# Regrouping the three-term split matmuls across output tiles in the projection, output, up and down phases

A Trainium2 kernel in raw Bass, reviewed for correctness before it was run.

## The reference

~~~python
import functools
import jax, jax.numpy as jnp
from jax import lax
import numpy as np
D_MODEL = 2048
BATCH = 1
SEQ = 128
DEPTH = 1
DEC_BATCH = 1
DEC_SEQ = 256
PAST_LEN = 128
GRID_W = 64
HEAD_DIM = 64
MIX_W = D_MODEL
A_W = 3 * MIX_W // 8
B_W = MIX_W // 4
C_W = MIX_W - A_W - B_W
HA = A_W // HEAD_DIM
HC = C_W // HEAD_DIM
WIN_R = 8
WIN_C = 16
QBLK_C = WIN_C
KBLK_C = 2 * WIN_C
CONV_K = 31
W_RANK = 64
A_RANK = 64
G_RANK = 128
D_FF = 11 * D_MODEL // 4
N_MOD = 6
Q_BLOCK = 128
SPLIT_SIZES = (A_W, A_W, A_W, B_W, B_W, C_W, C_W, C_W, W_RANK, W_RANK, A_RANK, A_RANK, G_RANK)
IN_COLS = 3 * A_W + 2 * B_W + 3 * C_W + 2 * W_RANK + 2 * A_RANK + G_RANK
ATTN_SCALE = HEAD_DIM ** -0.5
DECAY_SCALE = 0.606531
RMS_EPS = 1e-6
LN_EPS = 1e-5
GN_EPS = 64e-5
L2_EPS = 1e-12
MASK_VALUE = -1e30
kernel_name = 'hybrid_diffusion_natten_conformer_rwkv7_step'
def rmsnorm(x, g):
    x32 = x.astype(jnp.float32)
    y = x32 * lax.rsqrt(jnp.mean(x32 * x32, axis=-1, keepdims=True) + RMS_EPS)
    return (y * g.astype(jnp.float32)).astype(x.dtype)
def ada_modulation(cvec, w_mod, b_mod):
    m = jax.nn.silu(cvec) @ w_mod + b_mod
    return jnp.split(m[:, None, :], N_MOD, axis=-1)
def split_columns(proj):
    cuts, acc = [], 0
    for s in SPLIT_SIZES[:-1]:
        acc += s
        cuts.append(acc)
    return jnp.split(proj, cuts, axis=-1)
def depthwise_conv(x, w, b):
    k = w.shape[0]
    y = lax.conv_general_dilated(x, w[:, None, :].astype(x.dtype), window_strides=(1,),
                                 padding=[((k - 1) // 2, k // 2)],
                                 dimension_numbers=('NWC', 'WIO', 'NWC'),
                                 feature_group_count=x.shape[-1])
    return y + b.astype(x.dtype)
def context_attention(q, k, v):
    bsz, s_len, n_h, d_h = q.shape
    nb = s_len // Q_BLOCK
    qb = jnp.moveaxis(q.reshape(bsz, nb, Q_BLOCK, n_h, d_h), 1, 0)
    def block(qi):
        s = jnp.einsum('bqhd,bkhd->bhqk', qi, k).astype(jnp.float32) * ATTN_SCALE
        p = jax.nn.softmax(s, axis=-1).astype(v.dtype)
        return jnp.einsum('bhqk,bkhd->bqhd', p, v)
    out = lax.map(block, qb)
    return jnp.moveaxis(out, 0, 1).reshape(bsz, s_len, n_h * d_h)
def neighbourhood_attention(q, k, v, ctx_k, ctx_v, rpb):
    bsz, t_len, n_h, d_h = q.shape
    rows = t_len // GRID_W
    kr = min(WIN_R, rows)
    n_cb = GRID_W // QBLK_C
    qg = q.reshape(bsz, rows, GRID_W, n_h, d_h)
    kg = k.reshape(bsz, rows, GRID_W, n_h, d_h)
    vg = v.reshape(bsz, rows, GRID_W, n_h, d_h)
    qcol = np.arange(GRID_W).reshape(n_cb, QBLK_C)
    key_start = np.clip(np.arange(n_cb) * QBLK_C - WIN_C // 2, 0, GRID_W - KBLK_C)
    col_idx = key_start[:, None] + np.arange(KBLK_C)[None, :]
    win_start = np.clip(qcol - WIN_C // 2, 0, GRID_W - WIN_C)
    kcol = col_idx[:, None, :]
    col_valid = (kcol >= win_start[:, :, None]) & (kcol < win_start[:, :, None] + WIN_C)
    col_bias_idx = np.clip(kcol - qcol[:, :, None] + WIN_C - 1, 0, 2 * WIN_C - 2)
    rpb32 = rpb.astype(jnp.float32)
    def row_block(i):
        rs = jnp.clip(i - kr // 2, 0, rows - kr)
        k_blk = lax.dynamic_slice_in_dim(kg, rs, kr, axis=1)[:, :, col_idx]
        v_blk = lax.dynamic_slice_in_dim(vg, rs, kr, axis=1)[:, :, col_idx]
        q_row = lax.dynamic_index_in_dim(qg, i, axis=1, keepdims=False).reshape(bsz, n_cb, QBLK_C, n_h, d_h)
        row_bias_idx = rs + jnp.arange(kr) - i + WIN_R - 1
        bias = rpb32[:, row_bias_idx][:, :, col_bias_idx].transpose(0, 2, 3, 1, 4)
        s_loc = jnp.einsum('bnqhd,brnkhd->bhnqrk', q_row, k_blk).astype(jnp.float32) * ATTN_SCALE + bias[None]
        s_loc = jnp.where(col_valid[:, :, None, :], s_loc, MASK_VALUE)
        s_loc = s_loc.reshape(bsz, n_h, n_cb, QBLK_C, kr * KBLK_C)
        s_ctx = jnp.einsum('bnqhd,bphd->bhnqp', q_row, ctx_k).astype(jnp.float32) * ATTN_SCALE
        p = jax.nn.softmax(jnp.concatenate([s_loc, s_ctx], axis=-1), axis=-1).astype(v.dtype)
        p_loc = p[..., :kr * KBLK_C].reshape(bsz, n_h, n_cb, QBLK_C, kr, KBLK_C)
        p_ctx = p[..., kr * KBLK_C:]
        o = (jnp.einsum('bhnqrk,brnkhd->bnqhd', p_loc, v_blk)
             + jnp.einsum('bhnqp,bphd->bnqhd', p_ctx, ctx_v.astype(v.dtype)))
        return o.reshape(bsz, GRID_W, n_h, d_h)
    out = lax.map(row_block, jnp.arange(rows))
    return jnp.moveaxis(out, 0, 1).reshape(bsz, t_len, n_h * d_h)
def conv_module(glu_a, glu_b, conv_w, conv_b, ln_g, ln_b):
    u = glu_a * jax.nn.sigmoid(glu_b)
    u = depthwise_conv(u, conv_w, conv_b).astype(jnp.float32)
    mu = jnp.mean(u, axis=-1, keepdims=True)
    var = jnp.mean(jnp.square(u - mu), axis=-1, keepdims=True)
    u = (u - mu) * lax.rsqrt(var + LN_EPS) * ln_g.astype(jnp.float32) + ln_b.astype(jnp.float32)
    return jax.nn.silu(u).astype(glu_a.dtype)
def wkv_scan(r, w, k, v, z, b, s0, reverse):
    xs = tuple(jnp.moveaxis(t, 1, 0) for t in (r, w, k, v, z, b))
    def step(s, inp):
        r_t, w_t, k_t, v_t, z_t, b_t = inp
        sz = jnp.einsum('bhvk,bhk->bhv', s, z_t)
        s = s * w_t[:, :, None, :] + sz[..., None] * b_t[:, :, None, :] + v_t[..., None] * k_t[:, :, None, :]
        return s, jnp.einsum('bhvk,bhk->bhv', s, r_t)
    s_final, o = lax.scan(step, s0, xs, reverse=reverse)
    return jnp.moveaxis(o, 0, 1), s_final
def rwkv7_bidirectional(r, k, v, xw_f, xw_b, xa_f, xa_b, xg, lp, s0_f, s0_b):
    f32 = jnp.float32
    bsz, t_len, _ = r.shape
    hd = lambda t: t.astype(f32).reshape(bsz, t_len, HC, HEAD_DIM)
    r_h, k_h, v_h = hd(r), hd(k), hd(v)
    kk = k_h * lp['k_k'].astype(f32).reshape(HC, HEAD_DIM)
    kk = kk * lax.rsqrt(jnp.sum(kk * kk, axis=-1, keepdims=True) + L2_EPS)
    k_a = lp['k_a'].astype(f32).reshape(HC, HEAD_DIM)
    r_k = lp['r_k'].astype(f32)
    def one_direction(xw, xa, d, s0, reverse):
        w = jnp.exp(-DECAY_SCALE * jax.nn.sigmoid(
            lp['w0'][d].astype(f32) + jnp.tanh(xw.astype(f32)) @ lp['w_lora'][d].astype(f32)))
        a = jax.nn.sigmoid(lp['a0'][d].astype(f32) + xa.astype(f32) @ lp['a_lora'][d].astype(f32))
        w, a = hd(w), hd(a)
        k_d = k_h * (1.0 + (a - 1.0) * k_a)
        o, s_fin = wkv_scan(r_h, w, k_d, v_h, -kk, kk * a, s0.astype(f32), reverse)
        bonus = jnp.sum(r_h * k_d * r_k, axis=-1, keepdims=True) * v_h
        return o, bonus, s_fin
    o_f, bonus_f, s_f = one_direction(xw_f, xa_f, 0, s0_f, False)
    o_b, bonus_b, s_b = one_direction(xw_b, xa_b, 1, s0_b, True)
    o = o_f + o_b
    mu = jnp.mean(o, axis=-1, keepdims=True)
    var = jnp.mean(jnp.square(o - mu), axis=-1, keepdims=True)
    o = ((o - mu) * lax.rsqrt(var + GN_EPS)).reshape(bsz, t_len, C_W)
    o = o * lp['ln_g'].astype(f32) + lp['ln_b'].astype(f32) + (bonus_f + bonus_b).reshape(bsz, t_len, C_W)
    g = jax.nn.sigmoid(xg.astype(f32)) @ lp['g_lora'].astype(f32)
    return o * g, s_f, s_b
def conv_ffn(h, w_up, dw_w, dw_b, w_down):
    u, gv = jnp.split(h @ w_up, 2, axis=-1)
    u = depthwise_conv(u, dw_w, dw_b)
    return (jax.nn.silu(u) * gv) @ w_down
def trunk_layer(x, cvec, attend, s0_f, s0_b, lp):
    bsz, t_len, _ = x.shape
    sh1, sc1, g1, sh2, sc2, g2 = ada_modulation(cvec, lp['w_mod'], lp['b_mod'])
    h = rmsnorm(x, lp['n1']) * (1.0 + sc1) + sh1
    (q, k, v, glu_a, glu_b, r, kc, vc, xw_f, xw_b, xa_f, xa_b, xg) = split_columns(h @ lp['w_in'])
    to_heads = lambda t: t.reshape(bsz, t_len, HA, HEAD_DIM)
    k_h, v_h = to_heads(k), to_heads(v)
    y_a = attend(to_heads(q), k_h, v_h)
    y_b = conv_module(glu_a, glu_b, lp['conv_w'], lp['conv_b'], lp['conv_ln_g'], lp['conv_ln_b'])
    y_c, s_f, s_b = rwkv7_bidirectional(r, kc, vc, xw_f, xw_b, xa_f, xa_b, xg, lp, s0_f, s0_b)
    y = jnp.concatenate([y_a.astype(x.dtype), y_b, y_c.astype(x.dtype)], axis=-1) @ lp['w_out']
    x = x + g1 * y
    h2 = rmsnorm(x, lp['n2']) * (1.0 + sc2) + sh2
    x = x + g2 * conv_ffn(h2, lp['w_up'], lp['ffn_conv_w'], lp['ffn_conv_b'], lp['w_down'])
    return x, k_h, v_h, s_f.astype(x.dtype), s_b.astype(x.dtype)
def setup_inputs(seed: int = 0) -> dict:
    key = jax.random.key(seed)
    keys = jax.random.split(key, 40)
    def nrm(i, shape, scale):
        return jax.random.normal(keys[i], shape, jnp.float32) * scale
    L = DEPTH
    return {
        'x_prompt': nrm(0, (BATCH, SEQ, D_MODEL), 1.0),
        'x_sample': nrm(1, (DEC_BATCH, DEC_SEQ, D_MODEL), 1.0),
        'cache_k': nrm(2, (DEC_BATCH, L, PAST_LEN, HA, HEAD_DIM), 1.0),
        'cache_v': nrm(3, (DEC_BATCH, L, PAST_LEN, HA, HEAD_DIM), 1.0),
        'state_fwd': nrm(4, (DEC_BATCH, L, HC, HEAD_DIM, HEAD_DIM), 0.3),
        'state_bwd': nrm(5, (DEC_BATCH, L, HC, HEAD_DIM, HEAD_DIM), 0.3),
        'c': nrm(6, (DEC_BATCH, D_MODEL), 1.0),
        'c_ctx': nrm(7, (D_MODEL,), 1.0),
        'norm1_g': 1.0 + nrm(8, (L, D_MODEL), 0.1),
        'norm2_g': 1.0 + nrm(9, (L, D_MODEL), 0.1),
        'w_mod': nrm(10, (L, D_MODEL, N_MOD * D_MODEL), 0.5 * D_MODEL ** -0.5),
        'b_mod': nrm(11, (L, N_MOD * D_MODEL), 0.01),
        'w_in': nrm(12, (L, D_MODEL, IN_COLS), D_MODEL ** -0.5),
        'w_out': nrm(13, (L, MIX_W, D_MODEL), MIX_W ** -0.5),
        'rpb': nrm(14, (L, HA, 2 * WIN_R - 1, 2 * WIN_C - 1), 0.2),
        'conv_w': nrm(15, (L, CONV_K, B_W), CONV_K ** -0.5),
        'conv_b': nrm(16, (L, B_W), 0.01),
        'conv_ln_g': 1.0 + nrm(17, (L, B_W), 0.1),
        'conv_ln_b': nrm(18, (L, B_W), 0.01),
        'rwkv_w0': nrm(19, (L, 2, C_W), 1.0),
        'rwkv_w_lora': nrm(20, (L, 2, W_RANK, C_W), W_RANK ** -0.5),
        'rwkv_a0': nrm(21, (L, 2, C_W), 0.5),
        'rwkv_a_lora': nrm(22, (L, 2, A_RANK, C_W), A_RANK ** -0.5),
        'rwkv_g_lora': nrm(23, (L, G_RANK, C_W), G_RANK ** -0.5),
        'rwkv_k_k': 1.0 + nrm(24, (L, C_W), 0.1),
        'rwkv_k_a': 1.0 + nrm(25, (L, C_W), 0.1),
        'rwkv_r_k': nrm(26, (L, HC, HEAD_DIM), 0.1),
        'rwkv_ln_g': 1.0 + nrm(27, (L, C_W), 0.1),
        'rwkv_ln_b': nrm(28, (L, C_W), 0.01),
        'w_up': nrm(29, (L, D_MODEL, 2 * D_FF), D_MODEL ** -0.5),
        'ffn_conv_w': nrm(30, (L, 3, D_FF), 3 ** -0.5),
        'ffn_conv_b': nrm(31, (L, D_FF), 0.01),
        'w_down': nrm(32, (L, D_FF, D_MODEL), D_FF ** -0.5),
        'final_g': 1.0 + nrm(33, (D_MODEL,), 0.1),
    }
def reference(x_prompt, x_sample, cache_k, cache_v, state_fwd, state_bwd, c, c_ctx,
              norm1_g, norm2_g, w_mod, b_mod, w_in, w_out, rpb, conv_w, conv_b, conv_ln_g, conv_ln_b,
              rwkv_w0, rwkv_w_lora, rwkv_a0, rwkv_a_lora, rwkv_g_lora, rwkv_k_k, rwkv_k_a, rwkv_r_k,
              rwkv_ln_g, rwkv_ln_b, w_up, ffn_conv_w, ffn_conv_b, w_down, final_g):
    xp, xs = x_prompt, x_sample
    c_prompt = c_ctx[None, :]
    zero_state = jnp.zeros((xp.shape[0], HC, HEAD_DIM, HEAD_DIM), xp.dtype)
    ks, vs, sfs, sbs = [], [], [], []
    for l in range(DEPTH):
        lp = {
            'n1': norm1_g[l], 'n2': norm2_g[l], 'w_mod': w_mod[l], 'b_mod': b_mod[l],
            'w_in': w_in[l], 'w_out': w_out[l],
            'conv_w': conv_w[l], 'conv_b': conv_b[l], 'conv_ln_g': conv_ln_g[l], 'conv_ln_b': conv_ln_b[l],
            'w0': rwkv_w0[l], 'w_lora': rwkv_w_lora[l], 'a0': rwkv_a0[l], 'a_lora': rwkv_a_lora[l],
            'g_lora': rwkv_g_lora[l], 'k_k': rwkv_k_k[l], 'k_a': rwkv_k_a[l], 'r_k': rwkv_r_k[l],
            'ln_g': rwkv_ln_g[l], 'ln_b': rwkv_ln_b[l],
            'w_up': w_up[l], 'ffn_conv_w': ffn_conv_w[l], 'ffn_conv_b': ffn_conv_b[l], 'w_down': w_down[l],
        }
        xp, k_ctx, v_ctx, s_f, s_b = trunk_layer(xp, c_prompt, context_attention, zero_state, zero_state, lp)
        ks.append(k_ctx)
        vs.append(v_ctx)
        sfs.append(s_f)
        sbs.append(s_b)
        attend = functools.partial(neighbourhood_attention, ctx_k=cache_k[:, l], ctx_v=cache_v[:, l], rpb=rpb[l])
        xs, _, _, _, _ = trunk_layer(xs, c, attend, state_fwd[:, l], state_bwd[:, l], lp)
    y_prompt = rmsnorm(xp, final_g)
    y_sample = rmsnorm(xs, final_g)
    new_cache_k = jnp.stack(ks, axis=1)
    new_cache_v = jnp.stack(vs, axis=1)
    new_state_fwd = jnp.stack(sfs, axis=1)
    new_state_bwd = jnp.stack(sbs, axis=1)
    return (y_prompt, y_sample, new_cache_k, new_cache_v, new_state_fwd, new_state_bwd)
_drawn_inputs = setup_inputs
def setup_inputs(seed=0):
    import zlib
    import numpy as np
    out = dict(_drawn_inputs(seed))
    spreads = {}
    factors = {'cache_k': 3.666,
     'cache_v': 3.022,
     'state_fwd': 8.0,
     'state_bwd': 8.0,
     'b_mod': 2.76,
     'rpb': 64.0,
     'conv_b': 8.0,
     'conv_ln_g': 5.575,
     'conv_ln_b': 64.0,
     'rwkv_k_k': 8.05,
     'rwkv_ln_g': 6.253,
     'rwkv_ln_b': 64.0,
     'ffn_conv_b': 37.925}
    for name, (base, spread) in spreads.items():
        noise = np.random.default_rng([zlib.crc32(name.encode()), seed]).standard_normal(out[name].shape)
        drawn = base * np.exp(spread * noise) if base else spread * noise
        out[name] = __import__('jax').numpy.asarray(drawn.astype(out[name].dtype))
    for name, factor in factors.items():
        out[name] = (out[name] * factor).astype(out[name].dtype)
    return out
~~~

## The kernel before

This version passed the check below.

Parts that the change does not touch are left out, as marked.

~~~python
from contextlib import ExitStack
import concourse.bass as bass
from concourse import mybir
ALU = mybir.AluOpType
ACT = mybir.ActivationFunctionType
F32 = mybir.dt.float32
F32R = mybir.dt.float32r
AX = mybir.AxisListType
P = 128
D = 2048
KT = D // P
TOK = 3 * P
HD = 64
HA = 12
HC = 12
CHUNK = 64
DFF = 11 * D // 4
FT = DFF // P
CONV_K = 31
PADC = CONV_K // 2
BT = 4
GRID = 64
BLK = 256
KP = KT // 2
PIECE = KP * BLK
RING = 4
KQ = KP // 2
PART = KQ * BLK
PARTS = KT // KQ
SPLITS = 4
DECAY = 0.606531
SCALE = HD ** -0.5
LEVELS = 5
C_ID = 0
C_M4 = C_ID + P
C_BONES = C_M4 + 2 * 4 * P
C_XM = C_BONES + P
C_SAME2 = C_XM + 2 * LEVELS * P
C_COL = C_SAME2 + P
C_ZERO = C_COL + GRID
C_MEAN = C_ZERO + P
C_SEL = C_MEAN + P
C_END = C_SEL + 4
MG = 4
MOD_W = MG * BLK
MOD_KP = PIECE // MOD_W
MP = KT // MOD_KP
N_MOD = 6 * D // MOD_W
IN_BLOCKS = ([("chan", "q", 256 * j, 256, 2 * j) for j in range(3)]
# ... lines 50 to 59 left out
N_EARLY = 2 * D // MOD_W
MOD_ORDER = [2, 0, 3, 1] + list(range(N_EARLY, N_MOD))
EARLY_IN = 6
PARKED = 3
EARLY_AT = (1, 4, 7, 9, 12, 14)
STREAM = [("mod", i, p) for i in range(2) for p in range(MP)]
# ... lines 66 to 74 left out
P_OUT = 2 * len(STREAM)
OUT_W = 512
OUT_KQ = PART // OUT_W
OUT_PARTS = KT // OUT_KQ
N_OUT = D // OUT_W
P_UP = P_OUT + OUT_PARTS * N_OUT
P_DOWN = P_UP + 2 * PARTS * (DFF // BLK)
DOWN_KT = 2
DOWN_W = PIECE // DOWN_KT
ORDER = []
# ... lines 85 to 94 left out
DONE = {n: pos + 1 for pos, n in enumerate(ORDER)}
MOD_LAST = {2 * n + 1: i for n, (kind, i, p) in enumerate(STREAM) if kind == "mod" and p == MP - 1}
ACCS = ([(j, True) for j in range(PARKED)] + [(j, False) for j in (*range(PARKED, EARLY_IN), *range(PARKED))]
        + [(j, False) for j in range(EARLY_IN, len(IN_BLOCKS))])
ACC_END = {acc: 2 * n + 2 for n, (kind, i, p) in enumerate(STREAM) if kind == "in"
           for acc in ([(i, True)] if i < PARKED and p == 0 else []) + ([(i, False)] if p == pieces(i) - 1 else [])}
IN_LAST = {end - 1: acc for acc, end in ACC_END.items()}
MOD_END = {i: n + 1 for n, i in MOD_LAST.items()}
PAIRS = KT // 2
SPLIT = [n for n in range(P_OUT) if STREAM[n // 2][0] == "in"]
N_SPLIT = len(SPLIT)
RANK = {n: k for k, n in enumerate(SPLIT)}
def rank(n):
    return RANK[n] if n < P_OUT else n - P_OUT + N_SPLIT
def part_at(k):
    return SPLIT[k] if k < N_SPLIT else k - N_SPLIT + P_OUT
FRONT = MOD_END[3] + SPLITS
H_AT = {MOD_END[1] + SPLITS - 1: (0, 1, 2, 3)}
H_AT.update((MOD_END[3] + k, (4 + 2 * k, 5 + 2 * k)) for k in range(2))
LAG_TAKE = SPLITS + 3
BANKS = 6
ITEMS = []
# ... lines 117 to 122 left out
ATT = [(t, h) for t in range(3) for h in range(HA)]
NP = len(ATT) // 2
GROUPS = 3
UNITS = [(0, 0, 0, True), (0, 1, 0, False), (1, 0, 0, True), (2, 1, 0, True), (2, 0, 2, False), (1, 1, 2, False)]
NG = len(UNITS)
NU = GROUPS * NG
FINAL = {1: (0, 0, (0, 1)), 4: (1, 2, (3, 4)), 5: (2, 1, (2, 5))}
HH = HC // GROUPS
HW = HH * HD
CT = HW // P
SHIFT = dict(ZU=-1, QMq=-1, QMms=-1, QM=-1, S0=-1, S1=-1, O=-1, OL0=-1, OL1=-1, OS=-1, F0=-2, F1=-2, F1a=-2, F1b=-2, F2=-2, Fb=-2, k0b=0, out=0)
# ... lines 134 to 136 left out
ORDER_PE = ["ZU", "X0", "lora", "QMq", "T0", "QMms", "X1", "cum", "T1", "S0", "OL0", "X2", "S1", "OL1", "T2",
           "F1", "OS", "out", "AV", "X3", "tr", "T3", "in", "F2", "X4", "A", "T4", "Nt"]
ORDER_ACT = ["ZU", "X0", "tanh", "X1", "eW", "exps", "X2", "eT", "X3", "out", "AV", "tr", "X4", "F2"]
ORDER_DVE = ["F0", "ks", "k0b", "T0", "F1a", "QM", "T1", "S0", "bon", "b", "S1", "T2", "til",
            "kk", "k0", "F1b", "T3", "O", "in", "kkb", "k0r", "T4", "T0i", "Nt", "Am", "F2"]
ORDER_POOL = ["F0", "TTp", "bon", "Fb", "Bb", "kk", "dP", "k0r"]
# ... lines 143 to 152 left out
PERIODS = range(-1, NU + 2)
def unit(v):
    return (v % 2, v // NG, *UNITS[v % NG])
def slot(h):
    return (h % 2) * CT + h // 2
def bank_of(m):
    return 2 + m % BANKS
def evacs(eng, m):
    return sum(1 for it in ITEMS[:m] if it[5] == eng)
def build(nc, a, out):
    ctx = ExitStack()
    with ctx:
        def sb(name, cols, dt=F32, where=ctx):
            return where.enter_context(nc.sbuf_tensor(name, [P, cols], dt))
        def sem(name):
            return ctx.enter_context(nc.semaphore(name))
        def carve(t, at, *dims):
            n = 1
            for d in dims:
# ... lines 172 to 191 left out
        NA = 52900 - C_END - 4 * P - 2 * KT - 192 - 2 * KT - 64 - 11 - RING * PIECE - 2 * SPLITS * PART - 2 * KT * TOK - 2400
# ... lines 193 to 211 left out
        ps_t = ctx.enter_context(nc.psum_tensor("ps", [P, 8 * 512], F32))
        ps = ps_t[:, :].rearrange("p (b n) -> p b n", b=8)
        ident = consts[:, C_ID:C_ID + P]
        O_RKV = NA - 3 * 2304 - 3 * TOK
        O_PART = O_RKV
# ... lines 217 to 228 left out
        CW = TOK + PADC
# ... lines 230 to 264 left out
        O_MIX = o
# ... lines 266 to 312 left out
        UPW = TOK + 3
# ... lines 314 to 324 left out
        G_dram = nc.dram_tensor("gate_rows", [2, 2, D], F32, kind="Internal").ap()
        X_dram = nc.dram_tensor("x_mid", [3, P, D], F32, kind="Internal").ap()
        E_dram = nc.dram_tensor("rpb_padded", [HA, 7, P], F32, kind="Internal").ap()
        EL = HA * 7 * P
        R_dram = nc.dram_tensor("rpb_rows", [GRID, EL], F32, kind="Internal").ap()
# ... lines 330 to 387 left out
        def used(eng, n):
            if n < P_DOWN:
                eng.wait_ge(s_blk, DONE.get(n, n + 1))
            else:
                eng.wait_ge(s_kd, n - P_DOWN + 1)
# ... lines 393 to 403 left out
        def _(sp):
            def load(n, src, k):
                if n >= RING:
                    if 2 * (n - RING) < P_OUT and STREAM[n - RING][0] == "mod":
                        sp.wait_ge(s_blk, DONE[2 * (n - RING) + 1])
                    else:
                        sp.wait_ge(s_lo, rank(2 * (n - RING) + 1) + 1)
                at = (n % RING) * PIECE
                sp.dma_start(ring[:, at:at + 2 * width(2 * n)].rearrange("p (k c) -> p k c", k=k), src).then_inc(s_w[n % RING], 16)
            def load_piece(n, w, c0, cols, p, kp=KP):
                src = w[kp * P * p:kp * P * (p + 1), c0:c0 + cols]
                load(n, src.rearrange("(k p) c -> p k c", p=P), kp)
# ... lines 416 to 428 left out
            def params(gr, rows=range(12)):
# ... lines 430 to 435 left out
                for i in rows:
                    b = gr % 2 if i < 9 else closing(gr)
                    if i == 8:
                        for d in range(2):
                            sp.dma_start(par[b][half(1 - d), i, :], a["rwkv_a_lora"][0, d, :, cs]).then_inc(s_par[b], 16)
                        continue
                    ap = src[i].broadcast_to([P, HW]) if i < 7 or i in (9, 10) else src[i]
                    sp.dma_start(par[b][:, i, :], ap).then_inc(s_par[b] if i < 9 else s_parf[b], 16)
            def states(gr):
                for d in range(2):
                    src = a["state_fwd" if d == 0 else "state_bwd"][0, 0, HH * gr:HH * gr + HH]
                    sp.dma_start(sraw[half(d), :].rearrange("p (h k) -> p h k", h=HH),
                                 src.rearrange("h v k -> v h k")).then_inc(s_sraw, 16)
            sp.wait_ge(s_blk, P_OUT)
            sp.wait_ge(s_E1, 32)
            bias_rows(sp, 1)
# ... lines 452 to 503 left out
            for i in range(DFF // BLK):
                load_block(P_UP + 2 * PARTS * i, a["w_up"][0], BLK * i, BLK)
                if i == 0:
                    sp.wait_ge(s_oc, 3 * N_OUT)
                    sp.dma_start(X_dram.rearrange("t p c -> p t c"), x2).then_inc(s_xs, 16)
                load_block(P_UP + 2 * PARTS * i + PARTS, a["w_up"][0], DFF + BLK * i, BLK)
# ... lines 510 to 529 left out
        def _(pool):
# ... lines 531 to 557 left out
            pool.wait_ge(s_E1, 16)
            pool.wait_ge(s_blk, FRONT + 24)
            pool.dma_start(R_dram, bass.AP(E_dram.tensor, 0, [[0, GRID], [1, EL]])).then_inc(s_E1, 16)
            pool.wait_ge(s_E1, 32)
            pool.wait_ge(s_blk, P_OUT)
            pool.dma_start(cv, a["cache_v"][0, 0].rearrange("t h d -> t (h d)")).then_inc(s_cache, 16)
            pool.dma_start(ck, a["cache_k"][0, 0].rearrange("t h d -> t (h d)")).then_inc(s_cache, 16)
# ... lines 565 to 636 left out
                    if v >= 2:
                        pool.wait_ge(s_rZU, v - 1)
                    nc.gpsimd.tensor_copy(TTm[z], idb).then_inc(s_rT0p, 1)
                elif step == "Bb":
                    pool.wait_ge(s_rtil, 2 * v + 2)
                    pool.wait_ge(s_rexp, 2 * v + 2)
                    if v >= 2:
                        pool.wait_ge(s_rZU, v - 1)
                    nc.gpsimd.tensor_copy(ZA[z][:, :, 0, :], eE[z].rearrange("p (h c) -> p h c", h=HH))
                    pool_tt(Bbar[z], btil[z], eT[z], ALU.mult)
                    pool_tt(Kbar[z], ktil[z], eT[z], ALU.mult).then_inc(s_rpl, 1)
            for u in PERIODS:
                if u == 3:
                    pool.wait_ge(s_cy, 1)
                    pool_tt(yl[:, 6:6 + BT, :], cz, yh[:, 6:6 + BT, :].bitcast(F32), ALU.subtract).then_inc(s_cyh, 1)
                for step in steps(ORDER_POOL, u):
                    if step != ("kk", 0):
                        rwkv_step(u, *step)
            root(stat[:, 28:31])
            for t in range(3):
                root(stat[:, 36 + t:37 + t], s_froot)
        @block.tensor
        def _(pe):
            mm, tr = nc.tensor.matmul, nc.tensor.transpose
            def three(o_, lh, ll, rh, rl, start, stop):
                mm(o_, lh, rh, start=start, stop=False)
                mm(o_, lh, rl, start=False, stop=False)
                return mm(o_, ll, rh, start=False, stop=stop)
            def parts(n, k):
                w = width(n)
                z = rank(n) % SPLITS
                return (wh[z][:, 0:w].rearrange("p (k c) -> p k c", k=k),
                        wl[z][:, 0:w].rearrange("p (k c) -> p k c", k=k))
            pe.wait_ge(s_const, 16)
            pe.wait_ge(s_vrow, 16 * 12)
            for g, rows in enumerate((2 * KT, 128, 124, 100, 88)):
                tr(ps[:, g, 0:rows], vrow[0:rows, g, :], ident[0:rows, 0:rows]).then_inc(s_vt, 1)
            def turn_x(t):
                pe.wait_ge(s_xn, t + 1)
                for g in range(4):
                    n = 4 * t + g
                    bank = 5 + n % 3
                    if n >= 3:
                        pe.wait_ge(s_xc, n - 2)
                    for j in range(4):
                        last = tr(ps[:, bank, toks(j)], xn[:, t, toks(4 * g + j)], ident)
                    last.then_inc(s_xt, 1)
            def mod_part(n, i, p):
                q = MOD_KP * p + n % 2
                if q == 0 and i >= 2:
                    pe.wait_ge(s_mcol, i - 1)
                pe.wait_ge(s_w[n // 2 % RING], 16 * (n // 2 // RING + 1))
                w_raw = arrived(n).rearrange("p (g c) -> p g c", g=MG)
                for g in range(MG):
                    last = mm(ps[32 * g:32 * g + 2, i % 2, 0:BLK], c2_t[:, 2 * q:2 * q + 2], w_raw[:, g, :], start=(q == 0), stop=(q == KT - 1))
                last.then_inc(s_blk, 1)
            def mod_cols(i):
                pe.wait_ge(s_mrow, i + 1)
                for j in range(2):
                    last = mm(ps[:, i % 2, BLK + 2 * MG * j:BLK + 2 * MG * (j + 1)], modrow(i)[:, toks(j)],
                              ident.rearrange("p (g b) -> p g b", g=MG)[:, :, 0:2], start=True, stop=True)
                last.then_inc(s_mcT, 1)
            def in_part(n, j, p):
                kind, what, c0, w, _ = IN_BLOCKS[j]
                parked = j < PARKED
                m = next(m_ for m_, it in enumerate(ITEMS) if it[0] == (j, parked and p == 0))
                tiles = 3 if kind == "tok" else w // P
                if n % 2 == 0 and (parked or p == 0):
                    for s in range(tiles):
                        if m + s >= BANKS:
                            e = ITEMS[m + s - BANKS][5]
                            pe.wait_ge(s_eact if e == "act" else s_edve, evacs(e, m + s - BANKS + 1))
                if (j, p) in ((0, 0), (PARKED, 1)):
                    pe.wait_ge(s_h, (KP * p + KQ * (n % 2) + KQ) // 2)
                kq = half_kt(j)
                w_hi, w_lo = parts(n, kq)
                for s in range(tiles):
                    for k in range(kq):
                        q = kq * (2 * p + n % 2) + k
                        at = dict(start=(q == 0 or (parked and q == KP)), stop=(q == KT - 1 or (parked and q == KP - 1)))
                        if kind == "tok":
                            last = three(ps[:, bank_of(m + s), 0:w], hh[:, q, toks(s)], hl[:, q, toks(s)],
                                         w_hi[:, k, :], w_lo[:, k, :], **at)
                        else:
                            last = three(ps[:, bank_of(m + s), 0:TOK], w_hi[:, k, toks(s)], w_lo[:, k, toks(s)],
                                         hh[:, q, :], hl[:, q, :], **at)
                last.then_inc(s_blk, 1)
            pe.wait_ge(s_vc, 4)
            pe.wait_ge(s_c4, 1)
            pe.wait_ge(s_expb, 1)
            pe.wait_ge(s_mz, 1)
            for pos in range(P_OUT + 3):
                n = ORDER[pos] if pos < P_OUT else P_OUT
                if n < P_OUT:
                    kind, i, p = STREAM[n // 2]
                    if kind == "in":
                        pe.wait_ge(s_lo, rank(n) + 1)
                    (mod_part if kind == "mod" else in_part)(n, i, p)
                if n == MOD_END[0] + 5:
                    mod_cols(0)
                if n in (MOD_END[0] + 5, MOD_END[0] + 7, MOD_END[0] + 9):
                    turn_x((n - MOD_END[0] - 5) // 2)
                if n in (MOD_END[1] - 1, MOD_END[2], MOD_END[3] - 1):
                    mod_cols((MOD_END[1] - 1, MOD_END[2], MOD_END[3] - 1).index(n) + 1)
                before = ORDER[pos - 3] if pos >= 3 else -1
                if before in MOD_LAST and MOD_LAST[before] >= N_EARLY:
                    mod_cols(MOD_LAST[before])
            pe.wait_ge(s_eact, evacs("act", len(ITEMS)))
            pe.wait_ge(s_edve, evacs("dve", len(ITEMS)))
            pe.wait_ge(s_mcol, N_MOD)
# ... lines 747 to 772 left out
            def conv_cols():
                pe.wait_ge(s_cvr, 1)
                for i, at in enumerate((0, P + PADC, 2 * P + PADC)):
                    last = mm(ps[:, 5, i:i + 1], crow[0:1, at:at + P], consts[0:1, C_BONES:C_BONES + 1], start=True, stop=True)
                last.then_inc(s_cvar, 1)
            def conv_rows():
# ... lines 779 to 782 left out
            def scores(m):
                t = ATT[2 * m][0]
                i = ATT[2 * m][1] // 2
                if m >= 2:
                    pe.wait_ge(s_ex, 2 * m - 2)
                if t == 1 and i % 2 == 0:
                    pe.wait_ge(s_Bmask, i // 2 + 1)
                if t == 1 and i == 0:
                    pe.wait_ge(s_ckc, 2)
                banks = (0, 1) if m % 2 == 0 else (6, 7)
# ... lines 793 to 796 left out
                else:
                    for k, b in enumerate(banks):
                        mm(ps[:, b, 0:2 * P], ident, Bm[:, 2 * i + k, 4 - 2 * t:8 - 2 * t, :].rearrange("p r c -> p (r c)"), start=True, stop=False)
                    for r, b in zip(rows, banks):
                        mm(ps[:, b, 0:2 * P], qkT[r, i, toks(t)], qkT[r, 6 + i, P:TOK], start=False, stop=True)
                    for r, b in zip(rows, banks):
                        mm(ps[:, b, 2 * P:TOK], qkT[r, i, toks(t)], ckT[r, i, :], start=True, stop=True).then_inc(s_sc, 1)
# ... lines 804 to 849 left out
            def rwkv_step(u, step, v):
# ... lines 851 to 979 left out
                elif step == "A":
                    pe.wait_ge(s_rtc, v + 1)
                    for i in range(CT):
                        for c0 in range(2):
                            for q in range(2):
                                for hp in ((0, 1) if c0 == 0 else (1, 0)):
                                    c = half(hp ^ c0)
                                    o_ = ps[c, 2 + hp, 2 * P * i + P * q:2 * P * i + P * q + P]
                                    last = mm(o_, bkT[z][half(hp), q, i, c], zrT[z][half(hp), i, :, c], start=True, stop=True)
                    last.then_inc(s_rA, 1)
                elif step == "Nt":
# ... lines 991 to 1024 left out
                        last.then_inc(s_sT, 1)
                elif step == "F1":
                    pe.wait_ge(s_parf[closing(gr)], 16 * 3 * (1 + gr // 2))
                    if FINAL[v % NG][0]:
                        pe.wait_ge(s_fc, 3 * gr + FINAL[v % NG][0])
                    else:
                        pe.wait_ge(s_S0, 2 * gr + 2)
                    mm(ps[:, 7, 0:HW], lora[:, 2, toks(FINAL[v % NG][1])], par[closing(gr)][:, 11, :], start=True, stop=True).then_inc(s_fg, 1)
                elif step == "F2":
                    w_, t_, _ = FINAL[v % NG]
                    pe.wait_ge(s_fy, 3 * gr + w_ + 1)
                    for i in range(CT):
                        last = tr(ps[:, 7, toks(CT + i)], Oacc[t_][:, toks(i)], ident)
                    last.then_inc(s_fT, 1)
            def out_tile(j, p, t):
                n = P_OUT + OUT_PARTS * j + p
                pe.wait_ge(s_lo, rank(n) + 1)
                w_hi, w_lo = parts(n, OUT_KQ)
                if j >= 2 and p == 0:
                    pe.wait_ge(s_oc, 3 * (j - 2) + t + 1)
                if j == 0 and p == OUT_PARTS - 1:
                    pe.wait_ge(s_fc, 3 * GROUPS)
                for k in range(OUT_KQ):
                    q = OUT_KQ * p + k
                    last = three(ps[:, 3 * (j % 2) + t, 0:OUT_W], yh[:, q, toks(t)], yl[:, q, toks(t)],
                                 w_hi[:, k, :], w_lo[:, k, :], start=(q == 0), stop=(q == KT - 1))
                if t == 2:
                    last.then_inc(s_blk, 1)
            def out_part(j, p):
                for t in range(3):
                    out_tile(j, p, t)
            early_tiles = {(NU, "QMms"): [(0, 0)], (NU, "S0"): [(0, 1)], (NU, "S1"): [(0, 2)], (NU, "F2"): [(1, 0), (1, 1), (1, 2)],
                           (NU + 1, "F1"): [(2, 0)], (NU + 1, "F2"): [(2, 1), (2, 2)]}
            for u in PERIODS:
                for step, v in steps(ORDER_PE, u):
                    rwkv_step(u, step, v)
                    for p, t in early_tiles.get((u, step), ()):
                        if p == t == 0:
                            pe.wait_ge(s_rdone, NU - 1)
                        out_tile(0, p, t)
            pe.wait_ge(s_cyh, 1)
            for j in range(N_OUT):
                for p in range(0 if j else 3, OUT_PARTS):
                    out_part(j, p)
            def turn2(q):
                pe.wait_ge(s_xn2, q + 1)
                if q >= 2:
                    pe.wait_ge(s_hmp, 4 * (q - 1))
                for k in range(4 * q, 4 * q + 4):
                    last = tr(ps[:, 6 + q % 2, toks(k % 4)], xn2[:, 0, toks(k)], ident)
                last.then_inc(s_xtp, 1)
                for j in range(2):
                    if q:
                        pe.wait_ge(s_hms, 4 * (q - 1) + 2 * j + 2)
                    for k in range(2):
                        for t in range(2):
                            last = tr(ps[:, 4 + j, P * (2 * k + t):P * (2 * k + t + 1)], xn2[:, 1 + t, toks(4 * q + 2 * j + k)], ident)
                    last.then_inc(s_xts, 1)
            pe.wait_ge(s_oc, 3 * N_OUT)
            turn2(0)
            turn2(1)
            for i in range(DFF // BLK):
                for w in range(2):
                    if i >= 2:
                        pe.wait_ge(s_uc if w == 0 else s_uact, 2 * (i - 1))
                    for p in range(PARTS):
                        n = P_UP + PARTS * (2 * i + w) + p
                        pe.wait_ge(s_lo, rank(n) + 1)
                        if i == 0 and w == 0:
                            pe.wait_ge(s_h2, KQ * (p + 1))
                        w_hi, w_lo = parts(n, KQ)
                        for s in range(2):
                            for k in range(KQ):
                                q = KQ * p + k
                                last = three(ps[:, 4 * (i % 2) + 2 * w + s, 0:TOK], w_hi[:, k, toks(s)], w_lo[:, k, toks(s)],
                                             hh[:, q, :], hl[:, q, :], start=(q == 0), stop=(q == KT - 1))
                        last.then_inc(s_blk, 1)
                        if i == 0 and w == 0 and p < 2:
                            turn2(p + 2)
            def down_tile(q, f, t):
                w_hi, w_lo = parts(P_DOWN + q * FT + f, 1)
                z = (q * FT + f) % 3
                for c in range(2):
                    cs = slice(512 * c, 512 * c + 512)
                    last = three(ps[:, (6 * q + 2 * t + c) % 8, :], ah[z][:, toks(t)], al[z][:, toks(t)],
                                 w_hi[:, 0, cs], w_lo[:, 0, cs], start=(f == 0), stop=(f == FT - 1))
                return last
            pe.wait_ge(s_uact, FT - 2)
            for q in range(2):
                for f in range(FT - 3 * q):
                    i = q * FT + f
                    pe.wait_ge(s_lo, rank(P_DOWN + i) + 1)
                    pe.wait_ge(s_al, i + 1)
                    for t in range(3):
                        if i == 0 and t == 2:
                            pe.wait_ge(s_uc, FT)
                        if q == 1 and f == 0:
                            if t == 0:
                                pe.wait_ge(s_uact, FT)
                            else:
                                pe.wait_ge(s_dc, 2 * t)
                        last = down_tile(q, f, t)
                    last.then_inc(s_kd, 1)
            pe.wait_ge(s_lo, rank(P_DOWN + 2 * FT - 1) + 1)
            pe.wait_ge(s_al, 2 * FT)
            for t in range(3):
                for f in range(FT - 3, FT):
                    last = down_tile(1, f, t)
                last.then_inc(s_kt, 1)
        @block.scalar
        def _(ac):
            AC = nc.scalar.activation
# ... lines 1137 to 1141 left out
            def hi(n):
                k = rank(n)
                ac.wait_ge(s_w[n // 2 % RING], 16 * (n // 2 // RING + 1))
                if k >= SPLITS:
                    used(ac, part_at(k - SPLITS))
                AC(wh[k % SPLITS][:, 0:width(n)], arrived(n), ACT.Copy).then_inc(s_hi, 1)
            def mod_row(i):
                ac.wait_ge(s_blk, DONE[MOD_END[i] - 1])
                if i >= 2:
                    ac.wait_ge(s_mcT, i - 1)
                AC(modrow(i), ps[:, i % 2, 0:BLK], ACT.Copy).then_inc(s_mrow, 1)
            def h_hi(j):
                ac.wait_ge(s_mcol, 2 if j < PAIRS // 2 else 4)
                ac.wait_ge(s_hm, j + 1)
                for k in (2 * j, 2 * j + 1):
                    for g, cols in ((0, slice(0, P)), (1, slice(P, TOK))):
                        last = AC(hh[:, k, cols], xT[:, k, cols], ACT.Identity, bias=modcol[:, k, g:g + 1])
                last.then_inc(s_hh, 1)
            ac.wait_ge(s_vt, 1)
# ... lines 1161 to 1171 left out
            def take_items(b):
                for m, (n, kind, what, j, s, eng) in enumerate(ITEMS):
                    if eng != "act" or n != b:
                        continue
                    ac.wait_ge(s_blk, DONE[ACC_END[n] - 1])
                    if what == "parked":
                        AC(qpart[:, j + s, :], ps[:, bank_of(m), 0:TOK], ACT.Copy, scale=SCALE).then_inc(s_eact, 1)
                    elif what == "v":
                        w = IN_BLOCKS[n[0]][3]
                        AC(v_tok[:, s, j:j + w], ps[:, bank_of(m), 0:w], ACT.Copy).then_inc(s_eact, 1)
                    elif what == "rkv":
                        w = IN_BLOCKS[n[0]][3]
                        AC(rkv[:, s, j:j + w], ps[:, bank_of(m), 0:w], ACT.Copy).then_inc(s_eact, 1)
                    elif what == "glu_b":
                        if j:
                            ac.wait_ge(s_edve, evacs("dve", m))
                        AC(sgt[:, s, :], ps[:, bank_of(m), 0:TOK], ACT.Sigmoid).then_inc(s_eact, 1)
                    else:
                        f = (ACT.Tanh, ACT.Copy, ACT.Sigmoid)[j + s]
                        if j + s == 1:
                            AC(lora[half(1), 1, :], ps[half(0), bank_of(m), 0:TOK], f)
                            AC(lora[half(0), 1, :], ps[half(1), bank_of(m), 0:TOK], f).then_inc(s_eact, 1)
                        else:
                            AC(lora[:, j + s, :], ps[:, bank_of(m), 0:TOK], f).then_inc(s_eact, 1)
            for n in range(FRONT):
                if n in (MOD_END[1], MOD_END[2], MOD_END[3]):
# ... lines 1198 to 1236 left out
            def result(m):
                t, h = ATT[2 * m]
                ac.wait_ge(s_pv, m + 1)
                AC(yh[:, h // 2, toks(t)], ps[:, pv_bank(m), 0:P], ACT.Copy).then_inc(s_pvh, 1)
            for m in range(NP + 2):
                if m < NP:
# ... lines 1243 to 1313 left out
            for u in PERIODS:
                if u == 2:
                    ac.wait_ge(s_cs, BT)
                    AC(yh[:, 6:6 + BT, :], cz, ACT.Copy).then_inc(s_cy, 1)
                if u == NU:
                    hi(P_OUT)
# ... lines 1320 to 1329 left out
            def squares(j):
                ac.wait_ge(s_oc, 3 * (j + 1))
                for t in range(3):
                    AC(xn2[:, t, OUT_W * j:OUT_W * j + OUT_W], x2[:, t, OUT_W * j:OUT_W * j + OUT_W], ACT.Square, accum_out=ssq2[:, t, j:j + 1]).then_inc(s_ssq2, 1)
            for n in range(P_OUT, P_UP):
                if n >= P_OUT + 2 * OUT_PARTS and (n - P_OUT) % OUT_PARTS == OUT_PARTS // 2:
# ... lines 1336 to 1350 left out
            def h2_hi(k):
                ac.wait_ge(s_hms, k + 1)
                ac.wait_ge(s_hmp, k + 1)
                AC(hh[:, k, :], mtmp[:, k % 4], ACT.Copy).then_inc(s_hh2, 1)
            for k in range(KT + 1):
                if k < KT:
# ... lines 1357 to 1359 left out
            for b in range(2 * (DFF // BLK) + 1):
# ... lines 1361 to 1363 left out
                if b % 2:
                    i = b // 2
                    ac.wait_ge(s_blk, P_UP + PARTS * b)
                    ac.wait_ge(s_pad, 2)
                    for s in range(2):
# ... lines 1369 to 1373 left out
                elif b:
                    i = b // 2 - 1
                    if i == DFF // BLK - 1:
                        hi(P_DOWN)
                        AC(ah[0], act[:, 0, :], ACT.Copy).then_inc(s_ah, 1)
                    for s in range(2):
                        ac.wait_ge(s_ucv, 2 * i + s + 1)
# ... lines 1381 to 1383 left out
            for i in range(1, SPLITS):
                hi(P_DOWN + i)
            ac.wait_ge(s_uact, FT)
            for i in range(1, 2 * FT):
                if i >= SPLITS:
                    hi(P_DOWN + i)
                if i >= 3:
                    ac.wait_ge(s_kd, i - 2)
                AC(ah[i % 3], act[:, i % FT, :], ACT.Copy).then_inc(s_ah, 1)
                if i == FT + 9:
                    ac.wait_ge(s_al, FT + 6)
                    ac.wait_ge(s_dc, 6)
                    for t in range(3):
# ... lines 1397 to 1402 left out
            for t in range(3):
                for c in range(2):
                    ac.wait_ge(s_dc, 6 + 2 * t + c + 1)
                    cs = slice(DOWN_W + 512 * c, DOWN_W + 512 * c + 512)
                    AC(junk2[:, cs], x3[:, t, cs], ACT.Square, accum_out=fsq[:, t, 1 + c:2 + c]).then_inc(s_fss, 1)
                ac.wait_ge(s_fss, 3 + 2 * t + 2)
                if t:
# ... lines 1410 to 1412 left out
        def _(dv):
            V = nc.vector
# ... lines 1415 to 1432 left out
            def lo(n):
# ... lines 1434 to 1436 left out
                V.tensor_tensor(wl[k % SPLITS][:, 0:w], arrived(n), wh[k % SPLITS][:, 0:w].bitcast(F32),
                                ALU.subtract).then_inc(s_lo, 1)
            dv.wait_ge(s_csig, 1)
            V.tensor_tensor(c2_t[:, :].rearrange("p (k g) -> p g k", g=2), csig.rearrange("p (g k) -> p g k", g=2),
# ... lines 1441 to 1517 left out
            def take_items(b):
                for m, (n, kind, what, j, s, eng) in enumerate(ITEMS):
                    if eng != "dve" or n != b:
                        continue
                    dv.wait_ge(s_blk, DONE[ACC_END[n] - 1])
                    if what == "q":
                        dv.wait_ge(s_eact, evacs("act", 2 * PARKED))
                        V.scalar_tensor_tensor(qkT[:, j + s, :], ps[:, bank_of(m), 0:TOK], SCALE, qpart[:, j + s, :],
                                               ALU.mult, ALU.add).then_inc(s_edve, 1)
                    elif what == "k":
                        V.tensor_copy(qkT[:, 6 + j + s, :], ps[:, bank_of(m), 0:TOK]).then_inc(s_edve, 1)
                    else:
                        dv.wait_ge(s_eact, evacs("act", m))
# ... lines 1531 to 1534 left out
            def conv(n):
# ... lines 1536 to 1539 left out
                else:
                    dv.wait_ge(s_d, at[t])
                    at[t] = mark(V.scalar_tensor_tensor(cbuf[:, t, :], upad[:, t, j:j + CW], w, cbuf[:, t, :], ALU.mult, ALU.add))
            glu_end = ACC_END[max(it[0] for it in ITEMS if it[2] == "glu_a")] + LAG_TAKE
# ... lines 1544 to 1589 left out
            def key_scale(gr):
                link(V.tensor_scalar(par[gr % 2][:, 5, :], par[gr % 2][:, 5, :], 0.5, None, ALU.mult))
            def key_unit(tiles):
                take_root()
                for t in tiles:
# ... lines 1595 to 1646 left out
            def rwkv_step(u, step, v):
# ... lines 1648 to 1712 left out
                elif step == "b":
# ... lines 1714 to 1721 left out
                    V.scalar_tensor_tensor(eE[z], kkn[t], -2.0, eE[z], ALU.mult, ALU.mult)
                    dv.wait_ge(s_d, at)
                    V.scalar_tensor_tensor(kd[z], kd[z], 1.0, part(t, 768), ALU.add, ALU.mult).then_inc(s_rkd, 1)
                elif step == "til":
# ... lines 1726 to 1747 left out
                else:
                    w_, t_, pair = FINAL[v % NG]
                    O = Oacc[t_]
# ... lines 1751 to 1768 left out
                    else:
                        dv.wait_ge(s_fh, 3 * gr + w_ + 1)
                        ydst = slice(10 + CT * gr, 10 + CT * (gr + 1))
                        V.tensor_tensor(yl[:, ydst, toks(t_)], ps[:, 7, HW:2 * HW].rearrange("p (i c) -> p i c", i=CT),
                                        yh[:, ydst, toks(t_)].bitcast(F32), ALU.subtract).then_inc(s_fc, 1)
            for u in PERIODS:
                for step in steps(ORDER_DVE, u):
# ... lines 1776 to 1780 left out
            def residual(j):
                used(dv, P_OUT + OUT_PARTS * (j + 1) - 1)
                for t in range(3):
                    n = 3 * j + t
                    cs = slice(OUT_W * j, OUT_W * j + OUT_W)
                    link(V.tensor_tensor(ytmp[:, t % 2], ps[:, 3 * (j % 2) + t, 0:OUT_W], gb[:, min(t, 1), cs], ALU.mult))
                    V.tensor_tensor(x2[:, t, cs], x2[:, t, cs], ytmp[:, t % 2], ALU.add).then_inc(s_oc, 1)
                    dv.wait_ge(s_oc, n + 1)
            for j in range(N_OUT):
                for p in range(0 if j else 3, OUT_PARTS):
# ... lines 1791 to 1813 left out
            def h2_lo(k):
                dv.wait_ge(s_hh2, k + 1)
                V.tensor_tensor(hl[:, k, :], mtmp[:, k % 4], hh[:, k, :].bitcast(F32), ALU.subtract).then_inc(s_h2, 1)
            xn2_part(0)
            xn2_part(1)
# ... lines 1819 to 1832 left out
            for b in range(2 * (DFF // BLK) + 1):
# ... lines 1834 to 1836 left out
                if b == 2 * (DFF // BLK):
                    lo(P_DOWN)
                    dv.wait_ge(s_ah, 1)
                    V.tensor_tensor(al[0], act[:, 0, :], ah[0].bitcast(F32), ALU.subtract).then_inc(s_al, 1)
                    for i in range(1, SPLITS - 1):
                        lo(P_DOWN + i)
# ... lines 1843 to 1851 left out
                elif b:
                    i = b // 2 - 1
                    dv.wait_ge(s_blk, P_UP + PARTS * b)
                    for s in range(2):
                        f = 2 * i + s
# ... lines 1857 to 1874 left out
            for i in range(2 * FT):
                if i >= SPLITS:
                    lo(P_DOWN + i)
                if i:
                    dv.wait_ge(s_ah, i + 1)
                    V.tensor_tensor(al[i % 3], act[:, i % FT, :], ah[i % 3].bitcast(F32), ALU.subtract).then_inc(s_al, 1)
                if i == FT + 2:
                    dv.wait_ge(s_x3, 16)
                    dv.wait_ge(s_gb2, 16)
                    dv.wait_ge(s_kd, FT)
                    for t in range(3):
                        residual2(0, t)
                if i in (FT + 14, FT + 16, FT + 18):
# ... lines 1888 to 1890 left out
                    V.tensor_tensor(x3[:, t, 0:DOWN_W], x3[:, t, 0:DOWN_W], fg[:, 0:DOWN_W], ALU.mult).then_inc(s_fx, 1)
            dv.wait_ge(s_kd, 2 * FT - 3)
            dv.wait_ge(s_fgl, 16)
            def moments(t):
# ... lines 1895 to 1912 left out
_INS = ['x_prompt', 'x_sample', 'cache_k', 'cache_v', 'state_fwd', 'state_bwd', 'c', 'c_ctx', 'norm1_g', 'norm2_g',
# ... lines 1914 to 1916 left out
_OUTS = [("y_prompt", (1, 128, 2048)), ("y_sample", (1, 256, 2048)), ("new_cache_k", (1, 1, 128, 12, 64)),
# ... lines 1918 to 1943 left out
def kernel(**inputs):
# ... lines 1945 to 1950 left out
    for name in _INS + ["consts"]:
        a = _constants() if name == "consts" else _np.ascontiguousarray(inputs[name])
        arrays[f"in_{name}_dram"] = a
        args[name] = nc.dram_tensor(f"in_{name}_dram", a.shape, _mybir.dt.from_np(a.dtype), kind="ExternalInput").ap()
    for name, shape in _OUTS:
        outs[name] = nc.dram_tensor(f"out_{name}_dram", shape, F32, kind="ExternalOutput").ap()
# ... lines 1957 to 1960 left out
~~~

## The change

Each fp32 product is built from three matmuls on high and low parts: high·high, high·low and low·high. The change replaces the per-tile helper `three` with `threes`, which takes a list of output tiles and issues each of the three terms for all tiles before the next term. Where a call gets several tiles, consecutive matmuls then go to different PSUM banks, and in the down projection neighbouring matmuls share a stationary operand. The contraction loop moves outside the tile loop in the input, up and late output projections, while the arithmetic per tile and the signalling per weight part are meant to stay the same.

~~~diff
--- before.py
+++ after.py
@@ -657,12 +657,16 @@
                 root(stat[:, 36 + t:37 + t], s_froot)
         @block.tensor
         def _(pe):
             mm, tr = nc.tensor.matmul, nc.tensor.transpose
-            def three(o_, lh, ll, rh, rl, start, stop):
-                mm(o_, lh, rh, start=start, stop=False)
-                mm(o_, lh, rl, start=False, stop=False)
-                return mm(o_, ll, rh, start=False, stop=stop)
+            def threes(tiles, start, stop):
+                for o_, lh, ll, rh, rl in tiles:
+                    mm(o_, lh, rh, start=start, stop=False)
+                for o_, lh, ll, rh, rl in tiles:
+                    mm(o_, lh, rl, start=False, stop=False)
+                for o_, lh, ll, rh, rl in tiles:
+                    last = mm(o_, ll, rh, start=False, stop=stop)
+                return last
             def parts(n, k):
                 w = width(n)
                 z = rank(n) % SPLITS
                 return (wh[z][:, 0:w].rearrange("p (k c) -> p k c", k=k),
@@ -709,18 +713,17 @@
                 if (j, p) in ((0, 0), (PARKED, 1)):
                     pe.wait_ge(s_h, (KP * p + KQ * (n % 2) + KQ) // 2)
                 kq = half_kt(j)
                 w_hi, w_lo = parts(n, kq)
-                for s in range(tiles):
-                    for k in range(kq):
-                        q = kq * (2 * p + n % 2) + k
-                        at = dict(start=(q == 0 or (parked and q == KP)), stop=(q == KT - 1 or (parked and q == KP - 1)))
-                        if kind == "tok":
-                            last = three(ps[:, bank_of(m + s), 0:w], hh[:, q, toks(s)], hl[:, q, toks(s)],
-                                         w_hi[:, k, :], w_lo[:, k, :], **at)
-                        else:
-                            last = three(ps[:, bank_of(m + s), 0:TOK], w_hi[:, k, toks(s)], w_lo[:, k, toks(s)],
-                                         hh[:, q, :], hl[:, q, :], **at)
+                for k in range(kq):
+                    q = kq * (2 * p + n % 2) + k
+                    at = dict(start=(q == 0 or (parked and q == KP)), stop=(q == KT - 1 or (parked and q == KP - 1)))
+                    if kind == "tok":
+                        last = threes([(ps[:, bank_of(m + s), 0:w], hh[:, q, toks(s)], hl[:, q, toks(s)],
+                                        w_hi[:, k, :], w_lo[:, k, :]) for s in range(tiles)], **at)
+                    else:
+                        last = threes([(ps[:, bank_of(m + s), 0:TOK], w_hi[:, k, toks(s)], w_lo[:, k, toks(s)],
+                                        hh[:, q, :], hl[:, q, :]) for s in range(tiles)], **at)
                 last.then_inc(s_blk, 1)
             pe.wait_ge(s_vc, 4)
             pe.wait_ge(s_c4, 1)
             pe.wait_ge(s_expb, 1)
@@ -1045,15 +1048,27 @@
                 if j == 0 and p == OUT_PARTS - 1:
                     pe.wait_ge(s_fc, 3 * GROUPS)
                 for k in range(OUT_KQ):
                     q = OUT_KQ * p + k
-                    last = three(ps[:, 3 * (j % 2) + t, 0:OUT_W], yh[:, q, toks(t)], yl[:, q, toks(t)],
-                                 w_hi[:, k, :], w_lo[:, k, :], start=(q == 0), stop=(q == KT - 1))
+                    last = threes([(ps[:, 3 * (j % 2) + t, 0:OUT_W], yh[:, q, toks(t)], yl[:, q, toks(t)],
+                                    w_hi[:, k, :], w_lo[:, k, :])], start=(q == 0), stop=(q == KT - 1))
                 if t == 2:
                     last.then_inc(s_blk, 1)
             def out_part(j, p):
-                for t in range(3):
-                    out_tile(j, p, t)
+                if j < 2:
+                    for t in range(3):
+                        out_tile(j, p, t)
+                    return
+                n = P_OUT + OUT_PARTS * j + p
+                pe.wait_ge(s_lo, rank(n) + 1)
+                w_hi, w_lo = parts(n, OUT_KQ)
+                if p == 0:
+                    pe.wait_ge(s_oc, 3 * (j - 1))
+                for k in range(OUT_KQ):
+                    q = OUT_KQ * p + k
+                    last = threes([(ps[:, 3 * (j % 2) + t, 0:OUT_W], yh[:, q, toks(t)], yl[:, q, toks(t)],
+                                    w_hi[:, k, :], w_lo[:, k, :]) for t in range(3)], start=(q == 0), stop=(q == KT - 1))
+                last.then_inc(s_blk, 1)
             early_tiles = {(NU, "QMms"): [(0, 0)], (NU, "S0"): [(0, 1)], (NU, "S1"): [(0, 2)], (NU, "F2"): [(1, 0), (1, 1), (1, 2)],
                            (NU + 1, "F1"): [(2, 0)], (NU + 1, "F2"): [(2, 1), (2, 2)]}
             for u in PERIODS:
                 for step, v in steps(ORDER_PE, u):
@@ -1092,24 +1107,21 @@
                         pe.wait_ge(s_lo, rank(n) + 1)
                         if i == 0 and w == 0:
                             pe.wait_ge(s_h2, KQ * (p + 1))
                         w_hi, w_lo = parts(n, KQ)
-                        for s in range(2):
-                            for k in range(KQ):
-                                q = KQ * p + k
-                                last = three(ps[:, 4 * (i % 2) + 2 * w + s, 0:TOK], w_hi[:, k, toks(s)], w_lo[:, k, toks(s)],
-                                             hh[:, q, :], hl[:, q, :], start=(q == 0), stop=(q == KT - 1))
+                        for k in range(KQ):
+                            q = KQ * p + k
+                            last = threes([(ps[:, 4 * (i % 2) + 2 * w + s, 0:TOK], w_hi[:, k, toks(s)], w_lo[:, k, toks(s)],
+                                            hh[:, q, :], hl[:, q, :]) for s in range(2)], start=(q == 0), stop=(q == KT - 1))
                         last.then_inc(s_blk, 1)
                         if i == 0 and w == 0 and p < 2:
                             turn2(p + 2)
             def down_tile(q, f, t):
                 w_hi, w_lo = parts(P_DOWN + q * FT + f, 1)
                 z = (q * FT + f) % 3
-                for c in range(2):
-                    cs = slice(512 * c, 512 * c + 512)
-                    last = three(ps[:, (6 * q + 2 * t + c) % 8, :], ah[z][:, toks(t)], al[z][:, toks(t)],
-                                 w_hi[:, 0, cs], w_lo[:, 0, cs], start=(f == 0), stop=(f == FT - 1))
-                return last
+                at = [slice(512 * c, 512 * c + 512) for c in range(2)]
+                return threes([(ps[:, (6 * q + 2 * t + c) % 8, :], ah[z][:, toks(t)], al[z][:, toks(t)],
+                                w_hi[:, 0, at[c]], w_lo[:, 0, at[c]]) for c in range(2)], start=(f == 0), stop=(f == FT - 1))
             pe.wait_ge(s_uact, FT - 2)
             for q in range(2):
                 for f in range(FT - 3 * q):
                     i = q * FT + f
~~~

## The check

The check is the build for the chip, then a run in the instruction-level simulator with its race detector on. The run must end, and the outputs must be finite and agree with the reference within bounds. The ways it can end:

A. it passes
B. a data race: two accesses to the same memory (SBUF, PSUM or DRAM) that nothing orders, a PSUM bank conflict among them
C. a semaphore race: a wait that different increments can meet, or an increment or clear that is not ordered with a wait and can change what the wait sees
D. deadlock or hang: instructions wait on each other for ever, whether the build finds the cycle, the simulator stops, or the run times out
E. NaN or inf turns up in an output or on the way
F. wrong values: finite, but they differ from the reference by more than the check allows
G. a read of memory that was never written or still holds another tile's data, or an access out of bounds
H. the build refuses the kernel: no space, an operand or instruction that the hardware rules do not allow, or a check of the builder such as low-precision accumulation
I. the chip stops the program with an error

## The review, before the run

**Accumulation groups.** The main risk is that several open groups are now interleaved matmul by matmul. The Trainium skill's PSUM page says a starting matmul clears the written bits of its whole bank over the quadrants it writes, so two interleaved groups that each begin with `start` must not share a bank on the same quadrants.
- Input phase: `bank_of(m + s)` is 2 + (m+s) % 6 with at most three tiles, so the banks are distinct.
- Late output parts: `3 * (j % 2) + t` gives 0,1,2 or 3,4,5.
- Up projection: `4 * (i % 2) + 2 * w + s` gives two distinct banks.
- Down projection: `(6 * q + 2 * t + c) % 8` gives pairs 0/1, 2/3, 4/5 for q=0 and 6/7, 0/1, 2/3 for q=1.

No call puts two tiles in one bank. Only the first loop of `threes` carries `start`, and only the last carries `stop`. Each tile's first matmul at q=0 (or the parked q=KP) therefore clears its own bank.

**Order of sums.** Within one tile the sequence is still, per k, `lh·rh`, `lh·rl`, `ll·rh`, with k ascending. Only matmuls of different banks change places, so each element's accumulation order is unchanged. The tuple order matches the old arguments in all users: hh/hl/w_hi/w_lo for "tok", w_hi/w_lo/hh/hl for channels and for the up projection, yh/yl for output and ah/al for down.

**Bank reuse, input phase.** All waits on `s_eact`/`s_edve` run over every `s in range(tiles)` before the first matmul, so hoisting k exposes no bank early. The `s_h` wait also precedes both loops.

**Bank reuse, output phase.** This place deserves the least trust, because the per-tile waits were merged.
- The old waits at p=0 were `3 * (j - 2) + t + 1`, so 1,2,3 for j=2 and 4,5,6 for j=3.
- The new wait is `3 * (j - 1)`, so 3 and 6, equal to the strictest of the three.
- `residual(j)` raises `s_oc` three times, each after its linked PSUM read. At 3 the readers of banks 0–2 are finished, and at 6 those of banks 3–5.
- The later start could deadlock only if `residual(0)` or `residual(1)` needed PE work from the waiting part. `residual(j)` waits on `used(dv, P_OUT + OUT_PARTS * (j + 1) - 1)`, which is the last part of its own j. The old code raised `s_blk` only at t==2, after the same value 3 or 6 had been required. No cycle is added.

The `s_fc` wait applies only to j=0, and j<2 still goes through `out_tile`, as do the early tiles.

**Bank reuse, up and down.** The `s_uc`/`s_uact` waits stand ahead of both up tiles. For down, `s_uc` at t=2, `s_uact` at q=1 t=0, and `s_dc` at 2 and 4 come before `down_tile`. Each covers both of its banks. `turn2(p + 2)` still falls between parts, and its banks 4–7 do not meet up banks 0,1 of i=0, w=0.

**Counts.** `s_blk` rises once per part: `last.then_inc(s_blk, 1)` sits after the k loop in the input, up and new output paths. Output is 8 parts × 4 blocks = 32, as before. `s_kd` and `s_kt` are still raised by the callers on the returned matmul. That matmul is the last issued, and matmuls complete in order, so every tile of the part is covered.

**Split buffers.** `wh`/`wl` slots are freed through `used(...)` on `s_blk` or `s_kd`, which fire after the last read of the part. Reading `w_lo` or `w_hi` in a different order inside the part changes nothing.

**Names and shapes.** Slices and dtypes are unchanged. `at` in `down_tile` is a local list, and the comprehensions run at once, so there is no late binding. All visible uses of `three` are converted. A leftover call in an elided part of the PE block would stop the build, but the visible RWKV, attention and convolution steps use `mm` directly.

Chances: A 95%, B 1%, C 0.5%, D 1%, E 0.3%, F 0.7%, G 0.3%, H 1%, I 0.2%.
Forecast: A

## The result

The version passed the check. It also gave the right result on a Trainium2 chip.

## Which parts matter

Each of these was run through the same check:

- the change without its part at lines 1054 to 1055 (from `for t in range(3):`) of the kernel before: passed the check

## Why

The change reorders matmuls across PSUM banks but not within one bank. It keeps every wait at or above the strength it had.

**No call of `threes` puts two tiles in one bank.** A starting matmul clears the written bits of its whole bank over the quadrants it writes, by the rule that the review cites. Two interleaved groups that each begin with `start` on the same quadrants of one bank would therefore lose partial sums.
- The input phase writes `bank_of(m + s)`, which is `2 + m % BANKS` with six banks. A "tok" block has three tiles and any other block `w // P`, which is two in the block printed above.
- The late output parts write `3 * (j % 2) + t`: banks 0, 1, 2 or 3, 4, 5.
- The up projection writes `4 * (i % 2) + 2 * w + s`, which gives two neighbouring banks.
- The down projection writes `(6 * q + 2 * t + c) % 8`: pairs 0/1, 2/3, 4/5 for q=0 and 6/7, 0/1, 2/3 for q=1.

Had `threes` passed `start` to its second or third loop as well, the first term would have been overwritten. On a chip the result would have been finite wrong values (not run).

**Each element is summed in the same order.** For one tile the order is still `lh·rh`, `lh·rl`, `ll·rh`, with k ascending. In the input phase `at` depends on q and `parked`, not on s, so every tile of a step rightly gets the same flags.

**The merged output wait.** The old waits at p=0 were `3 * (j - 2) + t + 1`: 1, 2, 3 for j=2 and 4, 5, 6 for j=3. The new one, `pe.wait_ge(s_oc, 3 * (j - 1))`, asks for 3 and 6, the largest of each set. `residual` raises `s_oc` on the add that follows its linked PSUM read, so at 3 banks 0 to 2 have been read, and at 6 banks 3 to 5. Merged to the t=0 value, this wait alone would not have covered the reads of the other two banks.

The later start closes no cycle. The old part raised `s_blk` only at t=2, after the same 3 or 6. The output part that `residual(j)` waits for is the last one of its own j.

The run that kept the old per-tile `out_part` also passed. Both forms are sound, so this part is not needed for passing.

**Completion signals.** `threes` returns the last matmul it issues, and the Trainium skill's TensorE page says matmuls complete in program order. `last.then_inc(s_blk, 1)` after the k loop therefore covers every tile of the part. The count per part stays one; the output phase has 8 parts × 4 blocks = 32. `s_kd` and `s_kt` are raised on the matmul that `down_tile` returns. An increment inside the k loop would have raised `s_blk` too often and freed `wh`/`wl` slots too early (not run).

**Banks entering the up and down phases.** `turn2` uses banks 4 to 7, which up block i=1 writes with no `s_uc` or `s_uact` wait. By then the tensor engine has waited for `s_h2` up to `KQ * 4` = 16. `h2_lo` follows `h2_hi`, which follows `s_hms` and `s_hmp`. `turn2` waits on the same two semaphores before it reuses those banks, so they stand for the reads of those banks, though the readers themselves are left out above. In the down phase `s_uc`, `s_uact` and `s_dc` are still waited on before `down_tile`, which writes both banks of its pair.

**Not settled.** No timing is shown. No run isolates the input, up or down regrouping, and several readers lie in lines left out above. For them the argument rests on the unchanged waits and the passing runs.

## On a chip

The version also gave the right result on a Trainium2 chip, so no chip failure remained hidden behind the simulator pass in that run. The Trainium skill's PSUM page says two engines meeting in one bank and quadrant raise a hardware error, which depends on timing; what keeps them apart here is the semaphore waits in the code. Nothing shown says whether the regrouping is faster.

## The review in hindsight

The review was right. The deciding steps were the list of banks per call of `threes`, which showed that no call puts two tiles in one bank, and the numbers for the merged wait: 1, 2, 3 and 4, 5, 6 against the new 3 and 6. It also asked the right deadlock question, whether `residual` could need work from the waiting part, and closed it by noting that the old `s_blk` already came after the same value.

One check was right as far as it went. It cleared `turn2` against up banks 0 and 1 only, while up block i=1 writes banks 4 to 7, the same banks as `turn2`, without a bank wait of its own. The line that closes this is `pe.wait_ge(s_h2, KQ * (p + 1))`, which reaches 16 at i=0. The change did not touch that ordering, so the forecast was unaffected.

## What to carry to other kernels

When accumulation loops are interleaved across output tiles, list the PSUM bank of every group that is open at the same time, across calls too: groups open together that each begin with `start` need separate banks (or quadrants), because a starting matmul clears a whole bank's bits over the quadrants it writes. When several per-tile waits become one, compare the new value with the largest old one, then check that the producer of that value does not need work from the waiting part. Check that the increment still sits on the last matmul issued and is raised as often as before.
